# A change to a kernel

A Trainium2 kernel in Tile. Each change is traced through the code before it is run; then its result is given, and at the end why.

## The inputs

From the reference program:

~~~python
D_MODEL = 1024
BATCH = 1
SEQ = 512
DEPTH = 2
N_A = DEPTH // 2
N_B = DEPTH - N_A
PLE_DIM = 256
N_HEADS = 16
HEAD_DIM = 64
ROPE_DIM = 32
QK_DIM = HEAD_DIM + ROPE_DIM
Q_LORA = 384
KV_LORA = 256
MIX_WIDTH = N_HEADS * HEAD_DIM
MLA_IN = Q_LORA + KV_LORA + ROPE_DIM + MIX_WIDTH
SB_IN = 2 * MIX_WIDTH
ROPE_THETA = 10000.0
Q_BLOCK = 128
EPS = 1e-6
kernel_name = "yoco_mla_stickbreaking_hybrid"
_drawn_inputs = setup_inputs
def setup_inputs(seed: int = 0) -> dict:
    key = jax.random.key(seed)
    ks = jax.random.split(key, 24)
    def w(k, shape, fan_in):
        return jax.random.normal(k, shape, jnp.float32) * (fan_in ** -0.5)
    def gain(k, shape):
        return 1.0 + 0.02 * jax.random.normal(k, shape, jnp.float32)
    x = jax.random.normal(ks[0], (BATCH, SEQ, D_MODEL), jnp.float32)
    p = jax.random.normal(ks[1], (DEPTH, BATCH, SEQ, PLE_DIM), jnp.float32)
    offs = jax.random.randint(ks[2], (BATCH, 1), 0, 1024, dtype=jnp.int32)
    positions = offs + jnp.arange(SEQ, dtype=jnp.int32)[None, :]
    return {
        "x": x,
        "p": p,
        "positions": positions,
        "mla_ln_g": gain(ks[3], (N_A, D_MODEL)),
        "mla_w_in": w(ks[4], (N_A, D_MODEL, MLA_IN), D_MODEL),
        "mla_q_norm_g": gain(ks[5], (N_A, Q_LORA)),
        "mla_kv_norm_g": gain(ks[6], (N_A, KV_LORA)),
        "mla_w_q_up": w(ks[7], (N_A, Q_LORA, N_HEADS * QK_DIM), Q_LORA),
        "mla_w_kv_up": w(ks[8], (N_A, KV_LORA, N_HEADS * 2 * HEAD_DIM), KV_LORA),
        "mla_q_head_g": gain(ks[9], (N_A, QK_DIM)),
        "mla_k_head_g": gain(ks[10], (N_A, QK_DIM)),
        "mla_w_out": w(ks[11], (N_A, MIX_WIDTH, D_MODEL), MIX_WIDTH),
        "kv_ln_g": gain(ks[12], (D_MODEL,)),
        "w_kv_shared": w(ks[13], (D_MODEL, 2 * MIX_WIDTH), D_MODEL),
        "sb_ln_g": gain(ks[14], (N_B, D_MODEL)),
        "sb_w_in": w(ks[15], (N_B, D_MODEL, SB_IN), D_MODEL),
        "sb_w_out": w(ks[16], (N_B, MIX_WIDTH, D_MODEL), MIX_WIDTH),
        "ple_w_proj": w(ks[17], (DEPTH, PLE_DIM, D_MODEL), PLE_DIM),
        "ple_w_gate": w(ks[18], (DEPTH, D_MODEL, D_MODEL), D_MODEL),
    }
def setup_inputs(seed=0):
    import zlib
    import numpy as np
    out = dict(_drawn_inputs(seed))
    spreads = {}
    factors = {'mla_ln_g': 8.0,
     'mla_q_norm_g': 8.0,
     'mla_kv_norm_g': 8.0,
     'mla_q_head_g': 8.0,
     'mla_k_head_g': 8.0,
     'kv_ln_g': 8.0,
     'sb_ln_g': 8.0}
    for name, (base, spread) in spreads.items():
        noise = np.random.default_rng([zlib.crc32(name.encode()), seed]).standard_normal(out[name].shape)
        drawn = base * np.exp(spread * noise) if base else spread * noise
        out[name] = __import__('jax').numpy.asarray(drawn.astype(out[name].dtype))
    for name, factor in factors.items():
        out[name] = (out[name] * factor).astype(out[name].dtype)
    return out
~~~

## The kernel

This version passes the check below. Parts that the changes do not touch are left out, as marked.

~~~python
import concourse.bass as bass
from concourse import mybir
from concourse.masks import make_identity
F32 = mybir.dt.float32
F32R = mybir.dt.float32r
BF16 = mybir.dt.bfloat16
I32 = mybir.dt.int32
AF = mybir.ActivationFunctionType
ALU = mybir.AluOpType
AX = mybir.AxisListType
PSUM = bass.MemoryType.PSUM
DRAM = bass.MemoryType.DRAM
P = 128
S = 512
D = 1024
NK = D // P
NT = S // P
NH = 16
HD = 64
RD = 32
QK = HD + RD
QL = 384
KL = 256
GH = 4
NG = NH // GH
EPS = 1e-6
NEG = -1.0e30
NCOL = 29
C_LN, C_QN, C_KVN, C_KVLN, C_SBLN = 0, 8, 11, 13, 21
INV_FREQ = [1.0, 0.5623413324356079, 0.3162277638912201, 0.17782793939113617, 0.10000000149011612,
# ... lines 31 to 33 left out
PTC = 1664
def _two_pi_parts():
    import math
    rest = 2.0 * math.pi
    parts = []
    for _ in range(2):
        e = math.floor(math.log2(abs(rest)))
        q = 2.0 ** (e - 11)
        c = round(rest / q) * q
        parts.append(c)
        rest -= c
    parts.append(rest)
    return parts
def f32(ap):
    return ap.bitcast(F32)
def trunk_kernel(tc, A):
    from contextlib import ExitStack
    with ExitStack() as ctx:
        Trunk(ctx, tc, A).run()
class Trunk:
    def __init__(self, ctx, tc, A):
        self.tc, self.nc, self.A = tc, tc.nc, A
        self.cp = ctx.enter_context(tc.tile_pool(name="cp", bufs=1))
        self.sp = ctx.enter_context(tc.tile_pool(name="sp", bufs=1))
        self.pp = ctx.enter_context(tc.tile_pool(name="pp", bufs=1, space=PSUM))
        self.dp = ctx.enter_context(tc.tile_pool(name="dp", bufs=1, space=DRAM))
        self.n = 0
    BUFS = {"A": 8, "B": 10, "qk": 12, "gate": 8, "v": 2, "f": 7, "e": 4, "ws": 3, "wh": 2, "wl": 2, "R": 1,
            "sm": 16, "smg": 2, "g": 3, "s": 2, "t": 2, "o": 1}
    def t(self, shape, dt, tag):
        self.n += 1
        return self.sp.tile(shape, dt, tag=tag, name=f"{tag}{self.n}", bufs=self.BUFS[tag])
    def ps(self, shape, tag):
        self.n += 1
        return self.pp.tile(shape, F32, tag=tag, name=f"{tag}{self.n}", bufs=self.BUFS[tag])
    def const(self, shape, dt, name):
        return self.cp.tile(shape, dt, tag=name, name=name)
    def mm3(self, ps, wh, wl, xh, xl, first, last):
        mm = self.nc.tensor.matmul
        mm(ps, lhsT=wh, rhs=xl, start=first, stop=False)
        mm(ps, lhsT=wh, rhs=xh, start=False, stop=False)
        mm(ps, lhsT=wl, rhs=xh, start=False, stop=last)
    def split_w(self, src, shape, lo_engine=None):
        nc = self.nc
        wh = self.t(shape, F32R, "wh")
        wl = self.t(shape, F32R, "wl")
        nc.scalar.copy(out=wh, in_=src)
        (lo_engine or nc.gpsimd).tensor_tensor(out=wl, in0=src, in1=f32(wh), op=ALU.subtract)
        return wh, wl
    def load_w(self, src, shape):
        ws = self.t(shape, F32, "ws")
        self.nc.sync.dma_start(out=ws, in_=src)
        return ws
    def split_act(self, src, tag, scale=None, lo_engine=None):
        nc = self.nc
        if tag == "A":
            pair = self.t([P, 2, S], F32R, tag)
            hi, lo = pair[:, 0], pair[:, 1]
        else:
            hi, lo = [self.t([P, S], F32R, x) for x in ((tag, tag) if isinstance(tag, str) else tag)]
        if scale is None:
            nc.scalar.copy(out=hi, in_=src)
            (lo_engine or nc.vector).tensor_tensor(out=lo, in0=src, in1=f32(hi), op=ALU.subtract)
        else:
            nc.scalar.activation(hi, src, AF.Copy, scale=scale)
            nc.vector.scalar_tensor_tensor(out=lo, in0=src, scalar=scale, in1=f32(hi), op0=ALU.mult, op1=ALU.subtract)
        return hi, lo
    def gemm(self, w_dram, acts, evac, gain=None):
        for m in range(w_dram.shape[0]):
            self.gemm_chunk(w_dram[m], m, acts, evac, gain)
    def gemm_chunk(self, w_dram, m, acts, evac, gain=None):
        nc = self.nc
        nk = len(acts)
        ws = self.load_w(w_dram, [P, nk, P])
        lo_engine = None
        if gain is not None:
            nc.gpsimd.tensor_tensor(out=ws, in0=ws, in1=gain.unsqueeze(2).to_broadcast((P, nk, P)), op=ALU.mult)
            lo_engine = nc.vector
        wh, wl = self.split_w(ws, [P, nk, P], lo_engine)
        ps = self.ps([P, S], "g")
        for k in range(nk):
            xh, xl = acts[k]
            self.mm3(ps, wh[:, k], wl[:, k], xh, xl, k == 0, k == nk - 1)
        evac(m, ps)
    def row_of(self, col):
        nc = self.nc
        ps = self.ps([P, S], "o")
        for t in range(NT):
            nc.tensor.matmul(ps[:, t * P:(t + 1) * P], lhsT=col[:, t:t + 1].to_broadcast((P, P)), rhs=self.ident,
                             start=True, stop=True)
        r = self.t([P, S], F32, "R")
        nc.scalar.copy(out=r, in_=ps)
        return r
    def setup(self):
        nc, A = self.nc, self.A
        self.ident = self.const([P, P], F32, "ident")
        make_identity(nc, self.ident)
        self.identb = self.const([P, P], BF16, "identb")
        nc.vector.tensor_copy(out=self.identb, in_=self.ident)
        self.ones = self.const([P, P], F32, "ones")
        nc.vector.memset(self.ones, 1.0)
        self.mhalf = self.const([P, 1], F32, "mhalf")
        nc.vector.memset(self.mhalf, -0.5)
        self.mask = self.const([P, S], F32, "mask")
        nc.gpsimd.memset(self.mask, 0.0)
        nc.gpsimd.affine_select(out=self.mask[:, S - P:S], in_=self.mask[:, S - P:S], pattern=[[-1, P]],
                                compare_op=ALU.is_ge, fill=NEG, base=0, channel_multiplier=1)
        self.maskb = self.const([P, P], BF16, "maskb")
        nc.gpsimd.memset(self.maskb, 0.0)
        nc.gpsimd.affine_select(out=self.maskb, in_=self.maskb, pattern=[[-1, P]],
                                compare_op=ALU.is_ge, fill=NEG, base=-1, channel_multiplier=1)
        self.pt = []
        for i in range(2):
            pair = []
            for nm in "hl":
                t = self.const([P, PTC], F32R, f"pt{nm}{i}")
                nc.vector.memset(f32(t[:, 3 * 384 + 256:3 * 384 + 384]), 0.0)
                pair.append(t)
            self.pt.append(pair)
    def load_small(self):
        nc, A = self.nc, self.A
        self.hg = self.const([QK, 2], F32, "hg")
        nc.sync.dma_start(out=self.hg, in_=A["head_cols"])
        self.grow = self.const([P, 2 * RD], F32, "grow")
        nc.sync.dma_start(out=self.grow, in_=A["rope_gains"].to_broadcast((P, 2 * RD)))
        self.pos = self.const([P, NT], I32, "pos")
        nc.sync.dma_start(out=self.pos, in_=A["positions"])
    def rope_tables(self):
        nc = self.nc
        v = nc.vector
        H = RD // 2
        shp = [P, NT, H]
        inv = self.const([P, H], F32, "inv")
        for i, f in enumerate(INV_FREQ):
            nc.gpsimd.memset(inv[:, i:i + 1], f)
        posf = self.const([P, NT], F32, "posf")
        v.tensor_copy(out=posf, in_=self.pos)
        r = self.const(shp, F32, "ang")
        v.tensor_tensor(out=r, in0=posf.unsqueeze(2).to_broadcast(shp), in1=inv.unsqueeze(1).to_broadcast(shp),
                        op=ALU.mult)
        magic = 1.5 * 2.0 ** 23
        k = self.const(shp, F32, "turn")
        kh = self.const(shp, F32, "turnh")
        v.tensor_scalar(out=k, in0=r, scalar1=0.15915494309189535, scalar2=magic, op0=ALU.mult, op1=ALU.add)
        v.tensor_scalar(out=k, in0=k, scalar1=-magic, scalar2=None, op0=ALU.add)
        v.tensor_scalar(out=kh, in0=k, scalar1=1.0 / 2048, scalar2=magic, op0=ALU.mult, op1=ALU.add)
        v.tensor_scalar(out=kh, in0=kh, scalar1=-magic, scalar2=2048.0, op0=ALU.add, op1=ALU.mult)
        v.tensor_tensor(out=k, in0=k, in1=kh, op=ALU.subtract)
        for c in _two_pi_parts():
            for q in (kh, k):
                v.scalar_tensor_tensor(out=r, in0=q, scalar=-c, in1=r, op0=ALU.mult, op1=ALU.add)
        lim = 3.1415925
        v.tensor_scalar(out=r, in0=r, scalar1=lim, scalar2=-lim, op0=ALU.min, op1=ALU.max)
        cos, sin = k, kh
        nc.scalar.activation(sin, r, AF.Sin)
        v.scalar_tensor_tensor(out=r, in0=r, scalar=-1.0, in1=r, op0=ALU.mult, op1=ALU.max)
        v.tensor_scalar(out=r, in0=r, scalar1=-1.0, scalar2=1.5707963267948966, op0=ALU.mult, op1=ALU.add)
        nc.scalar.activation(cos, r, AF.Sin)
        self.tabs = []
        for i in range(2):
            ct = self.const([P, NT, RD], F32, f"ct{i}")
            st = self.const([P, NT, RD], F32, f"st{i}")
            g1 = self.grow[:, i * RD:i * RD + H].unsqueeze(1).to_broadcast(shp)
            g2 = self.grow[:, i * RD + H:(i + 1) * RD].unsqueeze(1).to_broadcast(shp)
            v.tensor_tensor(out=ct[:, :, 0:H], in0=cos, in1=g1, op=ALU.mult)
            v.tensor_tensor(out=ct[:, :, H:RD], in0=cos, in1=g2, op=ALU.mult)
            v.scalar_tensor_tensor(out=st[:, :, 0:H], in0=sin, scalar=-1.0, in1=g2, op0=ALU.mult, op1=ALU.mult)
            v.tensor_tensor(out=st[:, :, H:RD], in0=sin, in1=g1, op=ALU.mult)
            self.tabs.append((ct, st))
    def rope(self, out, x, ct, st):
        nc = self.nc
        H = RD // 2
        t1 = self.t(list(x.shape), F32, "f")
        if len(x.shape) == 4:
            ct, st = [a.unsqueeze(2).to_broadcast(x.shape) for a in (ct, st)]
        lo, hi = [(slice(None),) * (len(x.shape) - 1) + (q,) for q in (slice(0, H), slice(H, RD))]
        nc.gpsimd.tensor_tensor(out=t1[lo], in0=x[hi], in1=st[lo], op=ALU.mult)
        nc.gpsimd.tensor_tensor(out=t1[hi], in0=x[lo], in1=st[hi], op=ALU.mult)
        nc.gpsimd.tensor_tensor(out=out, in0=x, in1=ct, op=ALU.mult)
        nc.gpsimd.tensor_tensor(out=out, in0=out, in1=t1, op=ALU.add)
    def mla_in(self):
        nc, A = self.nc, self.A
        gc = self.const([P, NCOL], F32, "gc")
        self.gc = gc
        nc.sync.dma_start(out=gc, in_=A["gain_cols"])
        MC = (QL + KL) // P
        acc = [self.ps([P, S], "g") for _ in range(3)] + [self.ps([P, S], "s") for _ in range(2)]
        xacts = []
        sqx = self.t([P, S], F32, "f")
        for k in range(NK):
            xs = self.t([P, S], F32, "f")
            nc.sync.dma_start(out=xs, in_=A["xT"][k])
            ws = self.load_w(A["w_c"][k], [P, QL + KL])
            if k == 0:
                wr = self.const([P, NK, RD], F32, "wr")
                wrh = self.const([P, NK, RD], F32R, "wrh")
                wrl = self.const([P, NK, RD], F32R, "wrl")
            xh, xl = self.split_act(xs, "A", scale=gc[:, C_LN + k:C_LN + k + 1])
            xacts.append((xh, xl))
            wh, wl = self.split_w(ws, [P, QL + KL])
            for m in range(MC):
                self.mm3(acc[m], wh[:, m * P:(m + 1) * P], wl[:, m * P:(m + 1) * P], xh, xl, k == 0, k == NK - 1)
            if k == 0:
                nc.scalar.activation(sqx, xs, AF.Square)
            else:
                sq = self.t([P, S], F32, "f")
                nc.scalar.activation(sq, xs, AF.Square)
                nc.gpsimd.tensor_tensor(out=sqx, in0=sqx, in1=sq, op=ALU.add)
        self.xacts = xacts
        nc.sync.dma_start(out=wr, in_=A["w_r"])
        self.load_small()
        sqs = []
        lats = []
        for m in range(MC):
            lats.append(self.split_act(acc[m], "B", scale=gc[:, C_QN + m:C_QN + m + 1]))
            if m in (0, QL // P):
                sq = self.t([P, S], F32, "f")
                nc.scalar.activation(sq, acc[m], AF.Square)
                sqs.append(sq)
            else:
                s2 = self.t([P, S], F32, "f")
                nc.scalar.activation(s2, acc[m], AF.Square)
# ... lines 256 to 266 left out
        vx, vq, vkv, exx, euq, t0, skv2, krc = [w[:, i] for i in range(8)]
        v.tensor_scalar(out=vx, in0=st[:, 0], scalar1=1.0 / D, scalar2=EPS, op0=ALU.mult, op1=ALU.add)
        v.tensor_scalar(out=exx, in0=vx, scalar1=EPS, scalar2=None, op0=ALU.mult)
        v.scalar_tensor_tensor(out=vq, in0=st[:, 1], scalar=1.0 / QL, in1=exx, op0=ALU.mult, op1=ALU.add)
        v.scalar_tensor_tensor(out=vkv, in0=st[:, 2], scalar=1.0 / KL, in1=exx, op0=ALU.mult, op1=ALU.add)
        v.tensor_scalar(out=euq, in0=vq, scalar1=EPS, scalar2=None, op0=ALU.mult)
        self.euq = euq
        sx = self.const([P, 2, NT], F32, "sxkv")
        nc.gpsimd.tensor_tensor(out=sx[:, 0], in0=vx, in1=self.mhalf.to_broadcast((P, NT)), op=ALU.pow)
        nc.gpsimd.tensor_tensor(out=sx[:, 1], in0=vkv, in1=self.mhalf.to_broadcast((P, NT)), op=ALU.pow)
        self.sx, self.skv = sx[:, 0], sx[:, 1]
        v.scalar_tensor_tensor(out=skv2, in0=self.skv, scalar=1.0 / QK, in1=self.skv, op0=ALU.mult, op1=ALU.mult)
        self.skv2 = skv2
        self.R1 = self.row_of(self.sx)
        self.krw = (wr, wrh, wrl, t0, krc)
        hs = self.const([QK, 1], F32, "hs")
        nc.vector.memset(hs, QK ** -0.5)
        nc.vector.scalar_tensor_tensor(out=hs[0:HD], in0=self.hg[0:HD, 0:1], scalar=QK ** -0.5,
                                       in1=self.hg[0:HD, 1:2], op0=ALU.mult, op1=ALU.mult)
        self.hs = hs
    def k_rope(self):
        nc, v = self.nc, self.nc.vector
        wr, wrh, wrl, t0, krc = self.krw
        nc.scalar.copy(out=wrh, in_=wr)
        v.tensor_tensor(out=wrl, in0=wr, in1=f32(wrh), op=ALU.subtract)
        kt = self.ps([RD, S], "t")
        for k in range(NK):
            xh, xl = self.xacts[k]
            self.mm3(kt, wrh[:, k], wrl[:, k], xh, xl, k == 0, k == NK - 1)
        krt = self.t([RD, S], F32, "f")
        nc.scalar.copy(out=krt, in_=kt)
        kps = self.ps([P, NT, RD], "t")
        for t in range(NT):
            nc.tensor.transpose(kps[:, t], krt[:, t * P:(t + 1) * P], self.ident[0:RD, 0:RD])
        kr = self.const([P, NT, RD], F32, "kr")
        v.tensor_copy(out=kr, in_=kps)
        ksq = self.t([P, NT, RD], F32, "f")
        v.tensor_tensor(out=ksq, in0=kr, in1=kr, op=ALU.mult)
        v.tensor_reduce(t0, ksq, axis=AX.X, op=ALU.add)
        v.tensor_tensor(out=krc, in0=self.sx, in1=self.sx, op=ALU.mult)
        v.scalar_tensor_tensor(out=krc, in0=krc, scalar=1.0 / QK, in1=t0, op0=ALU.mult, op1=ALU.mult)
        v.tensor_scalar(out=krc, in0=krc, scalar1=EPS, scalar2=None, op0=ALU.add)
        self.krc = krc
        self.rope_tables()
        self.krot = self.const([P, NT, RD], F32, "krot")
        self.rope(self.krot, kr, *self.tabs[1])
    def gate_evac(self, R):
        nc = self.nc
        def evac(m, ps):
            g = self.t([P, S], F32, "gate")
            nc.vector.tensor_tensor(out=g, in0=ps, in1=R, op=ALU.mult)
            sg = self.t([P, S], F32, "f")
            nc.scalar.activation(sg, g, AF.Sigmoid)
            nc.gpsimd.tensor_tensor(out=g, in0=g, in1=sg, op=ALU.mult)
            self.gates[m] = g
        return evac
    def mla_group(self, g, res):
        nc, A, v = self.nc, self.A, self.nc.vector
        wq = self.load_w(A["w_q"][g], [P, 3, GH * QK])
        wqh, wql = self.split_w(wq, [P, 3, GH * QK])
        qn = [self.t([P, 2, GH, QK], F32, "A") for _ in range(2)]
        sm = self.t([P, 8, NT * GH], F32, "smg")
        ssq, uq, rq, ssk, uk, rk, fa, fb = [sm[:, i] for i in range(8)]
        for t in range(NT):
            ts = slice(t * P, (t + 1) * P)
            ps = self.ps([P, GH * QK], "g")
            for k in range(3):
                ch, cl = self.cq[k]
                self.mm3(ps, ch[:, ts], cl[:, ts], wqh[:, k], wql[:, k], k == 0, k == 2)
            sq = self.t([P, GH, QK], F32, "f")
            nc.scalar.activation(sq, ps, AF.Square)
            nc.scalar.copy(out=qn[t // 2][:, t % 2], in_=ps)
            v.tensor_reduce(ssq[:, t * GH:(t + 1) * GH], sq, axis=AX.X, op=ALU.add)
            if t == 1:
                yield
        b4 = lambda a: a.unsqueeze(2).to_broadcast((P, NT, GH))
        r4 = lambda a: a.rearrange("p (t h) -> p t h", t=NT)
        v.scalar_tensor_tensor(out=r4(uq), in0=r4(ssq), scalar=1.0 / QK, in1=b4(self.euq), op0=ALU.mult, op1=ALU.add)
        nc.gpsimd.tensor_tensor(out=rq, in0=uq, in1=self.mhalf.to_broadcast((P, NT * GH)), op=ALU.pow)
        for i, q in enumerate(qn):
            qa = q.rearrange("p t h d -> p (t h) d")
            n = 2 * GH
            v.tensor_tensor(out=qa, in0=qa, in1=rq[:, i * n:(i + 1) * n].unsqueeze(2).to_broadcast((P, n, QK)),
                            op=ALU.mult)
            self.rope(q[:, :, :, HD:QK], q[:, :, :, HD:QK], *[x[:, 2 * i:2 * i + 2] for x in self.tabs[0]])
        yield
        wk = self.load_w(A["w_kv"][g], [P, 2, 2 * GH * HD])
        wkh, wkl = self.split_w(wk, [P, 2, 2 * GH * HD])
        kn = [self.t([P, 2, GH, QK], F32, "A") for _ in range(2)]
        V = self.t([P, NT, GH, 2 * HD], F32R, "v")
        for t in range(NT):
            ts = slice(t * P, (t + 1) * P)
            ps = self.ps([P, 2, GH, HD], "g")
            for k in range(2):
                ch, cl = self.ckv[k]
                self.mm3(ps, ch[:, ts], cl[:, ts], wkh[:, k], wkl[:, k], k == 0, k == 1)
            sq = self.t([P, GH, HD], F32, "f")
            nc.scalar.activation(sq, ps[:, 0], AF.Square)
            nc.scalar.copy(out=kn[t // 2][:, t % 2, :, 0:HD], in_=ps[:, 0])
            v.tensor_reduce(ssk[:, t * GH:(t + 1) * GH], sq, axis=AX.X, op=ALU.add)
            self.v_evac(V[:, t], ps[:, 1], self.skv[:, t:t + 1])
            if t == 1:
                yield
        v.tensor_tensor(out=r4(uk), in0=r4(ssk), in1=b4(self.skv2), op=ALU.mult)
        v.tensor_tensor(out=r4(uk), in0=r4(uk), in1=b4(self.krc), op=ALU.add)
        nc.gpsimd.tensor_tensor(out=rk, in0=uk, in1=self.mhalf.to_broadcast((P, NT * GH)), op=ALU.pow)
        v.tensor_tensor(out=r4(fa), in0=r4(rk), in1=b4(self.skv), op=ALU.mult)
        v.tensor_tensor(out=r4(fb), in0=r4(rk), in1=b4(self.sx), op=ALU.mult)
        for i, k in enumerate(kn):
            ka = k.rearrange("p t h d -> p (t h) d")
            n = 2 * GH
            v.tensor_tensor(out=ka[:, :, 0:HD], in0=ka[:, :, 0:HD],
                            in1=fa[:, i * n:(i + 1) * n].unsqueeze(2).to_broadcast((P, n, HD)), op=ALU.mult)
            v.tensor_tensor(out=k[:, :, :, HD:QK],
                            in0=self.krot[:, 2 * i:2 * i + 2].unsqueeze(2).to_broadcast((P, 2, GH, RD)),
                            in1=r4(fb)[:, 2 * i:2 * i + 2].unsqueeze(3).to_broadcast((P, 2, GH, RD)), op=ALU.mult)
        res[:] = [qn, kn, V]
    def v_evac(self, V, ps, scale):
        nc = self.nc
        hi, lo, src = V[:, :, 0:HD], V[:, :, HD:2 * HD], ps
        nc.scalar.activation(hi, src, AF.Copy, scale=scale)
        nc.vector.scalar_tensor_tensor(out=lo, in0=src, scalar=scale, in1=f32(hi), op0=ALU.mult, op1=ALU.subtract)
    def head_t(self, src, hh, scale):
        nc = self.nc
        ps = self.ps([QK, S], "t")
        for t in range(NT):
            nc.tensor.transpose(ps[:, t * P:(t + 1) * P], src[t // 2][:, t % 2, hh], self.ident)
        hi = self.t([QK, S], F32R, "qk")
        lo = self.t([QK, S], F32R, "qk")
        if scale is None:
            nc.scalar.copy(out=hi, in_=ps)
            nc.vector.tensor_tensor(out=lo, in0=ps, in1=f32(hi), op=ALU.subtract)
        else:
            nc.scalar.activation(hi, ps, AF.Copy, scale=scale)
            nc.vector.scalar_tensor_tensor(out=lo, in0=ps, scalar=scale, in1=f32(hi), op0=ALU.mult, op1=ALU.subtract)
        return hi, lo
    def pt_evac(self, h, j, e):
        nc = self.nc
        pt = self.pt[h % 2]
        ps = self.ps([P, j + 1, P], "t")
        for c in range(j + 1):
            nc.tensor.transpose(ps[:, c], e[:, c * P:(c + 1) * P], self.ident)
        views = [bass.AP(x.tensor, x[:, j * P:(j + 1) * P].offset, [list(x.ap[0]), [384, j + 1], [1, P]]) for x in pt]
        nc.scalar.copy(out=views[0], in_=ps)
        nc.vector.tensor_tensor(out=views[1], in0=ps, in1=f32(views[0]), op=ALU.subtract)
    def av(self, h, V):
        nc = self.nc
        pt = self.pt[h % 2]
        hh = h % GH
        ps = self.ps([P, S], "o")
        for c in range(NT):
            q0 = min(c, NT - 2) * P
            for i, x in enumerate(pt):
                nc.tensor.matmul(ps[:, q0:S], lhsT=V[:, c, hh], rhs=x[:, c * 384 + q0:c * 384 + S],
                                 start=(c == 0 and i == 0), stop=(c == NT - 1 and i == 1))
        main, rest = (slice(0, HD), slice(HD, P)) if h % 2 == 0 else (slice(HD, P), slice(0, HD))
        if h % 2 == 0:
            self.opair = self.t([P, S], F32, "f")
        tmp = self.opair
        nc.scalar.copy(out=tmp[main], in_=ps[rest])
        nc.vector.tensor_tensor(out=tmp[main], in0=ps[main], in1=tmp[main], op=ALU.add)
        if h % 2 == 1:
            g = self.gates[h // 2]
            nc.gpsimd.tensor_tensor(out=g, in0=g, in1=tmp, op=ALU.mult)
    def mla_prep(self, h, qn, kn, V):
        hh = h % GH
        return self.head_t(qn, hh, self.hs) + self.head_t(kn, hh, None) + (V,)
    def mla_front(self, j, qh, ql, kh, kl, V):
        nc, v = self.nc, self.nc.vector
        n = (j + 1) * P
        nn = max(n, 2 * P)
        js = slice(j * P, n)
        ps = self.ps([P, S], "s")
        self.mm3(ps[:, 0:nn], qh[:, js], ql[:, js], kh[:, 0:nn], kl[:, 0:nn], True, True)
        e = self.t([P, S], F32, "e")
        st = self.t([P, 4], F32, "sm")
# ... lines 443 to 450 left out
    def sb_group(self, g, res):
        nc, A, v = self.nc, self.A, self.nc.vector
        ks, qs = {}, {}
        def k_evac(m, ps):
            kr = self.t([P, S], F32, "f")
            v.tensor_tensor(out=kr, in0=ps, in1=self.R2, op=ALU.mult)
            a = self.t([P, S], F32R, "B")
            b = self.t([P, S], F32R, "B")
            lo, hi = slice(0, HD), slice(HD, P)
            nc.scalar.copy(out=a[lo], in_=kr[lo])
            nc.scalar.copy(out=b[hi], in_=kr[hi])
            v.tensor_tensor(out=a[hi], in0=kr[lo], in1=f32(a[lo]), op=ALU.subtract)
            v.tensor_tensor(out=b[lo], in0=kr[hi], in1=f32(b[hi]), op=ALU.subtract)
            ks[2 * m], ks[2 * m + 1] = a, b
        def q_evac(m, ps):
            qr = self.t([P, S], F32, "f")
            v.tensor_tensor(out=qr, in0=ps, in1=self.R2, op=ALU.mult)
            for i, own in enumerate((slice(0, HD), slice(HD, P))):
                oth = slice(HD, P) if i == 0 else slice(0, HD)
                a = self.t([P, S], F32R, "qk")
                b = self.t([P, S], F32R, "qk")
                nc.scalar.copy(out=a[own], in_=qr[own])
                nc.scalar.copy(out=a[oth], in_=qr[own])
                v.tensor_tensor(out=b[own], in0=qr[own], in1=f32(a[own]), op=ALU.subtract)
                v.tensor_tensor(out=b[oth], in0=qr[own], in1=f32(a[own]), op=ALU.subtract)
                qs[2 * m + i] = (a, b)
        gkv = self.gc[:, C_KVLN:C_KVLN + NK]
        gsb = self.gc[:, C_SBLN:C_SBLN + NK]
        for m in (2 * g, 2 * g + 1):
            self.gemm_chunk(A["w_k"][m], m, self.x2, k_evac, gkv)
            yield
        for m in (2 * g, 2 * g + 1):
            self.gemm_chunk(A["w_sq"][m], m, self.x2, q_evac, gsb)
            yield
        V = self.t([P, NT, GH, 2 * HD], F32R, "v")
        halves = []
        for i in range(2):
            src = self.load_w(A["w_v"][g, i], [P, NK // 2, GH * HD])
            gk = self.gc[:, C_KVLN + i * 4:C_KVLN + i * 4 + 4].unsqueeze(2).to_broadcast((P, 4, GH * HD))
            nc.gpsimd.tensor_tensor(out=src, in0=src, in1=gk, op=ALU.mult)
            halves.append(self.split_w(src, [P, 4, GH * HD], nc.vector))
        for t in range(NT):
            ts = slice(t * P, (t + 1) * P)
            ps = self.ps([P, GH, HD], "g")
            for k in range(NK):
                xh, xl = self.x2[k]
                wh, wl = halves[k // 4]
                self.mm3(ps, xh[:, ts], xl[:, ts], wh[:, k % 4], wl[:, k % 4], k == 0, k == NK - 1)
            self.v_evac(V[:, t], ps, self.r2[:, t:t + 1])
            if t == 1:
                yield
        for m in (2 * g, 2 * g + 1):
            yield
            self.gemm_chunk(A["w_sg"][m], m, self.x2, self.gate_evac(self.R2), gsb)
        res[:] = [qs, ks, V]
    def sb_prep(self, h, qs, ks, V):
        return qs[h] + (ks[h], V)
    def sb_front(self, j, qa, qb, k, V):
        nc, v = self.nc, self.nc.vector
        n = (j + 1) * P
        nn = max(n, 2 * P)
        js = slice(j * P, n)
        ps = self.ps([P, S], "s")
        nc.tensor.matmul(ps[:, 0:nn], lhsT=qa[:, js], rhs=k[:, 0:nn], start=True, stop=False)
        nc.tensor.matmul(ps[:, 0:nn], lhsT=qb[:, js], rhs=k[:, 0:nn], start=False, stop=False)
        nc.tensor.matmul(ps[:, js], lhsT=self.identb, rhs=self.maskb, start=False, stop=True)
        om = self.t([P, S + 8], F32, "e")
# ... lines 518 to 524 left out
        return b
    def pp_gemm(self, i):
        nc, A = self.nc, self.A
        pacts = []
        for k in range(2):
            ps = self.t([P, S], F32, "f")
            nc.sync.dma_start(out=ps, in_=A["pT"][i, k])
            pacts.append(self.split_act(ps, "B"))
        self.ppt = [None] * NK
        big = self.t([P, NK // 2, S], F32, "v")
        for half in range(2):
            wh, wl = self.split_w(self.load_w(A["w_pp"][i, half], [P, 4, 2, P]), [P, 4, 2, P])
            for mc in range(4):
                ps = self.ps([P, S], "g")
                for k in range(2):
                    xh, xl = pacts[k]
                    self.mm3(ps, wh[:, mc, k], wl[:, mc, k], xh, xl, k == 0, k == 1)
                o = self.t([P, S], F32, "B") if half == 0 else big[:, mc]
                nc.scalar.copy(out=o, in_=ps)
                self.ppt[half * 4 + mc] = o
    def out_ple(self, i, w_out, resid, w_gate, finish):
        nc, A, v = self.nc, self.A, self.nc.vector
        x1 = [None] * NK
        def evac(m, ps):
            xs = self.t([P, S], F32, "f")
            nc.sync.dma_start(out=xs, in_=resid[m])
            v.tensor_tensor(out=xs, in0=ps, in1=xs, op=ALU.add)
            x1[m] = self.split_act(xs, "qk" if m < 6 else "B")
        self.gemm(w_out, self.og, evac)
        def evac2(m, ps):
            g = self.t([P, S], F32, "f")
            nc.scalar.activation(g, ps, AF.Sigmoid)
            nc.gpsimd.tensor_tensor(out=g, in0=g, in1=self.ppt[m], op=ALU.mult)
            v.tensor_tensor(out=g, in0=g, in1=f32(x1[m][0]), op=ALU.add)
            v.tensor_tensor(out=g, in0=g, in1=f32(x1[m][1]), op=ALU.add)
            finish(m, g)
        self.gemm(w_gate, x1, evac2)
    def layer(self, group, units, prep, front, prep_lead, lead, av_lag):
        grps, heads, es = {}, {}, {}
        NS = NH * NT
        GS = GH * NT
        gens = []
        for g in range(NG):
            grps[g] = []
            gens.append(group(g, grps[g]))
        for _ in gens[0]:
            pass
        done = [0] * NG
        for i in range(-prep_lead, NS + lead + av_lag):
            ip = i + prep_lead
            if ip < NS:
                g = ip // GS + 1
                if g < NG:
                    while done[g] * GS < units * (ip % GS + 1):
                        next(gens[g], None)
                        done[g] += 1
                if ip % NT == 0:
                    if ip % GS == 0:
                        for _ in gens[ip // GS]:
                            pass
                    heads[ip // NT] = prep(ip // NT, *grps[ip // GS])
            if 0 <= i < NS:
                es[i] = front(i % NT, *heads[i // NT])
            b = i - lead
            if 0 <= b < NS:
                self.pt_evac(b // NT, b % NT, es.pop(b))
            c = b - av_lag
            if 0 <= c < NS and c % NT == NT - 1:
                self.av(c // NT, heads[c // NT][-1])
        for i in range(NK):
            self.og[i] = self.split_act(self.gates[i], "A")
    def run(self):
        nc, A, v = self.nc, self.A, self.nc.vector
        self.setup()
        self.mla_in()
        self.gates = [None] * NK
        self.og = [None] * NK
        for m in range(NK):
            self.gemm_chunk(A["w_g"][m], m, self.xacts, self.gate_evac(self.R1))
            if m == 1:
                self.k_rope()
        self.layer(self.mla_group, 4, self.mla_prep, self.mla_front, 3, 2, 1)
        self.pp_gemm(0)
        x2d = self.dp.tile([NK, P, S], F32, tag="x2d", name="x2d")
        self.x2 = [None] * NK
        sqx = self.t([P, S], F32, "f")
        def fin0(m, x):
            nc.sync.dma_start(out=x2d[m], in_=x)
            self.x2[m] = self.split_act(x, "A")
            if m == 0:
                nc.scalar.activation(sqx, x, AF.Square)
            else:
                sq = self.t([P, S], F32, "f")
                nc.scalar.activation(sq, x, AF.Square)
                nc.gpsimd.tensor_tensor(out=sqx, in0=sqx, in1=sq, op=ALU.add)
        self.out_ple(0, A["w_o"][0], A["xT"], A["w_pg"][0], fin0)
        sps = self.ps([P, NT], "o")
        for t in range(NT):
            nc.tensor.matmul(sps[:, t:t + 1], lhsT=sqx[:, t * P:(t + 1) * P], rhs=self.ones[:, 0:1],
                             start=True, stop=True)
        r2 = self.const([P, NT], F32, "r2")
        v.tensor_scalar(out=r2, in0=sps, scalar1=1.0 / D, scalar2=EPS, op0=ALU.mult, op1=ALU.add)
        nc.gpsimd.tensor_tensor(out=r2, in0=r2, in1=self.mhalf.to_broadcast((P, NT)), op=ALU.pow)
        self.r2 = r2
        self.R2 = self.row_of(r2)
        self.gates = [None] * NK
        self.og = [None] * NK
        self.layer(self.sb_group, 8, self.sb_prep, self.sb_front, 2, 1, 1)
        self.pp_gemm(1)
        def fin1(m, x):
            nc.sync.dma_start(out=A["out"][m], in_=x)
        self.out_ple(1, A["w_o"][1], x2d, A["w_pg"][1], fin1)
def pack(inp):
# ... lines 638 to 640 left out
    def wst(w):
        k, m = w.shape
        return c(w.reshape(k // P, P, m // P, P).transpose(2, 1, 0, 3))
    def cols(g):
        return g.reshape(-1, P).T
# ... lines 646 to 668 left out
def kernel(**inputs):
# ... lines 670 to 675 left out
    A = {}
    for n, a in arrays.items():
        A[n] = nc.dram_tensor(f"in_{n}", a.shape, mybir.dt.from_np(a.dtype), kind="ExternalInput").ap()
    A["out"] = nc.dram_tensor("out", [NK, P, S], F32, kind="ExternalOutput").ap()
# ... lines 680 to 685 left out
~~~

## The check

Each version is built for the chip and then run in the instruction-level simulator with its race detector on. The run must end, and the outputs must be finite and agree with the reference within bounds. A version can fail by a data race, a semaphore race, a deadlock, NaN or inf, wrong values, a read of memory that it has not written, or a refusal by the build. The simulator fills memory that was never written with NaN and refuses most reads of bytes that still belong to an earlier tile. Tile gives a tile its slot at its first write; tiles of one tag take their slots in the order in which the code first writes them, while other ready work may be reordered; a deadlock over slots is found when the kernel is built.

## Change 1, to the kernel above

~~~diff
--- before.py
+++ after.py
@@ -58,7 +58,7 @@
         self.pp = ctx.enter_context(tc.tile_pool(name="pp", bufs=1, space=PSUM))
         self.dp = ctx.enter_context(tc.tile_pool(name="dp", bufs=1, space=DRAM))
         self.n = 0
-    BUFS = {"A": 8, "B": 10, "qk": 12, "gate": 8, "v": 2, "f": 7, "e": 4, "ws": 3, "wh": 2, "wl": 2, "R": 1,
+    BUFS = {"A": 8, "B": 10, "qk": 8, "hat": 6, "gate": 8, "v": 2, "f": 6, "e": 4, "ws": 3, "wh": 2, "wl": 2, "R": 1,
             "sm": 16, "smg": 2, "g": 3, "s": 2, "t": 2, "o": 1}
     def t(self, shape, dt, tag):
         self.n += 1
@@ -75,10 +75,11 @@
         mm(ps, lhsT=wl, rhs=xh, start=False, stop=last)
     def split_w(self, src, shape, lo_engine=None):
         nc = self.nc
+        lo_engine = lo_engine or self.lo_engine
         wh = self.t(shape, F32R, "wh")
         wl = self.t(shape, F32R, "wl")
         nc.scalar.copy(out=wh, in_=src)
-        (lo_engine or nc.gpsimd).tensor_tensor(out=wl, in0=src, in1=f32(wh), op=ALU.subtract)
+        lo_engine.tensor_tensor(out=wl, in0=src, in1=f32(wh), op=ALU.subtract)
         return wh, wl
     def load_w(self, src, shape):
         ws = self.t(shape, F32, "ws")
@@ -134,7 +135,7 @@
         nc.vector.memset(self.ones, 1.0)
         self.mhalf = self.const([P, 1], F32, "mhalf")
         nc.vector.memset(self.mhalf, -0.5)
-        self.mask = self.const([P, S], F32, "mask")
+        self.mask = self.const([P, S], BF16, "mask")
         nc.gpsimd.memset(self.mask, 0.0)
         nc.gpsimd.affine_select(out=self.mask[:, S - P:S], in_=self.mask[:, S - P:S], pattern=[[-1, P]],
                                 compare_op=ALU.is_ge, fill=NEG, base=0, channel_multiplier=1)
@@ -224,10 +225,6 @@
             xs = self.t([P, S], F32, "f")
             nc.sync.dma_start(out=xs, in_=A["xT"][k])
             ws = self.load_w(A["w_c"][k], [P, QL + KL])
-            if k == 0:
-                wr = self.const([P, NK, RD], F32, "wr")
-                wrh = self.const([P, NK, RD], F32R, "wrh")
-                wrl = self.const([P, NK, RD], F32R, "wrl")
             xh, xl = self.split_act(xs, "A", scale=gc[:, C_LN + k:C_LN + k + 1])
             xacts.append((xh, xl))
             wh, wl = self.split_w(ws, [P, QL + KL])
@@ -240,7 +237,6 @@
                 nc.scalar.activation(sq, xs, AF.Square)
                 nc.gpsimd.tensor_tensor(out=sqx, in0=sqx, in1=sq, op=ALU.add)
         self.xacts = xacts
-        nc.sync.dma_start(out=wr, in_=A["w_r"])
         self.load_small()
         sqs = []
         lats = []
@@ -278,7 +274,7 @@
         v.scalar_tensor_tensor(out=skv2, in0=self.skv, scalar=1.0 / QK, in1=self.skv, op0=ALU.mult, op1=ALU.mult)
         self.skv2 = skv2
         self.R1 = self.row_of(self.sx)
-        self.krw = (wr, wrh, wrl, t0, krc)
+        self.krw = (t0, krc)
         hs = self.const([QK, 1], F32, "hs")
         nc.vector.memset(hs, QK ** -0.5)
         nc.vector.scalar_tensor_tensor(out=hs[0:HD], in0=self.hg[0:HD, 0:1], scalar=QK ** -0.5,
@@ -286,9 +282,8 @@
         self.hs = hs
     def k_rope(self):
         nc, v = self.nc, self.nc.vector
-        wr, wrh, wrl, t0, krc = self.krw
-        nc.scalar.copy(out=wrh, in_=wr)
-        v.tensor_tensor(out=wrl, in0=wr, in1=f32(wrh), op=ALU.subtract)
+        t0, krc = self.krw
+        wrh, wrl = self.split_w(self.load_w(self.A["w_r"], [P, NK, RD]), [P, NK, RD])
         kt = self.ps([RD, S], "t")
         for k in range(NK):
             xh, xl = self.xacts[k]
@@ -310,21 +305,26 @@
         self.rope_tables()
         self.krot = self.const([P, NT, RD], F32, "krot")
         self.rope(self.krot, kr, *self.tabs[1])
-    def gate_evac(self, R):
-        nc = self.nc
+    def gate_raw(self, R, tag):
         def evac(m, ps):
-            g = self.t([P, S], F32, "gate")
-            nc.vector.tensor_tensor(out=g, in0=ps, in1=R, op=ALU.mult)
-            sg = self.t([P, S], F32, "f")
-            nc.scalar.activation(sg, g, AF.Sigmoid)
-            nc.gpsimd.tensor_tensor(out=g, in0=g, in1=sg, op=ALU.mult)
+            g = self.t([P, S], F32, tag)
+            self.nc.vector.tensor_tensor(out=g, in0=ps, in1=R, op=ALU.mult)
             self.gates[m] = g
         return evac
+    def silu(self, m):
+        nc = self.nc
+        sg = self.t([P, S], F32, "f")
+        nc.scalar.activation(sg, self.gates[m], AF.Sigmoid)
+        nc.gpsimd.tensor_tensor(out=self.gates[m], in0=self.gates[m], in1=sg, op=ALU.mult)
+    def gated(self, m):
+        o = self.outs[m]
+        self.nc.gpsimd.tensor_tensor(out=o, in0=o, in1=self.gates[m], op=ALU.mult)
+        self.og[m] = self.split_act(o, "A")
     def mla_group(self, g, res):
         nc, A, v = self.nc, self.A, self.nc.vector
         wq = self.load_w(A["w_q"][g], [P, 3, GH * QK])
         wqh, wql = self.split_w(wq, [P, 3, GH * QK])
-        qn = [self.t([P, 2, GH, QK], F32, "A") for _ in range(2)]
+        qn = [self.t([P, NT, 2, QK], F32, "hat") for _ in range(2)]
         sm = self.t([P, 8, NT * GH], F32, "smg")
         ssq, uq, rq, ssk, uk, rk, fa, fb = [sm[:, i] for i in range(8)]
         for t in range(NT):
@@ -335,7 +335,8 @@
                 self.mm3(ps, ch[:, ts], cl[:, ts], wqh[:, k], wql[:, k], k == 0, k == 2)
             sq = self.t([P, GH, QK], F32, "f")
             nc.scalar.activation(sq, ps, AF.Square)
-            nc.scalar.copy(out=qn[t // 2][:, t % 2], in_=ps)
+            for i in range(2):
+                nc.scalar.copy(out=qn[i][:, t].rearrange("p h d -> p (h d)"), in_=ps[:, 2 * i * QK:2 * (i + 1) * QK])
             v.tensor_reduce(ssq[:, t * GH:(t + 1) * GH], sq, axis=AX.X, op=ALU.add)
             if t == 1:
                 yield
@@ -344,15 +345,13 @@
         v.scalar_tensor_tensor(out=r4(uq), in0=r4(ssq), scalar=1.0 / QK, in1=b4(self.euq), op0=ALU.mult, op1=ALU.add)
         nc.gpsimd.tensor_tensor(out=rq, in0=uq, in1=self.mhalf.to_broadcast((P, NT * GH)), op=ALU.pow)
         for i, q in enumerate(qn):
-            qa = q.rearrange("p t h d -> p (t h) d")
-            n = 2 * GH
-            v.tensor_tensor(out=qa, in0=qa, in1=rq[:, i * n:(i + 1) * n].unsqueeze(2).to_broadcast((P, n, QK)),
+            v.tensor_tensor(out=q, in0=q, in1=r4(rq)[:, :, 2 * i:2 * i + 2].unsqueeze(3).to_broadcast((P, NT, 2, QK)),
                             op=ALU.mult)
-            self.rope(q[:, :, :, HD:QK], q[:, :, :, HD:QK], *[x[:, 2 * i:2 * i + 2] for x in self.tabs[0]])
+            self.rope(q[:, :, :, HD:QK], q[:, :, :, HD:QK], *self.tabs[0])
         yield
         wk = self.load_w(A["w_kv"][g], [P, 2, 2 * GH * HD])
         wkh, wkl = self.split_w(wk, [P, 2, 2 * GH * HD])
-        kn = [self.t([P, 2, GH, QK], F32, "A") for _ in range(2)]
+        kn = [self.t([P, NT, 2, QK], F32, "hat") for _ in range(2)]
         V = self.t([P, NT, GH, 2 * HD], F32R, "v")
         for t in range(NT):
             ts = slice(t * P, (t + 1) * P)
@@ -362,7 +361,8 @@
                 self.mm3(ps, ch[:, ts], cl[:, ts], wkh[:, k], wkl[:, k], k == 0, k == 1)
             sq = self.t([P, GH, HD], F32, "f")
             nc.scalar.activation(sq, ps[:, 0], AF.Square)
-            nc.scalar.copy(out=kn[t // 2][:, t % 2, :, 0:HD], in_=ps[:, 0])
+            for i in range(2):
+                nc.scalar.copy(out=kn[i][:, t, :, 0:HD], in_=ps[:, 0, 2 * i:2 * i + 2])
             v.tensor_reduce(ssk[:, t * GH:(t + 1) * GH], sq, axis=AX.X, op=ALU.add)
             self.v_evac(V[:, t], ps[:, 1], self.skv[:, t:t + 1])
             if t == 1:
@@ -373,13 +373,11 @@
         v.tensor_tensor(out=r4(fa), in0=r4(rk), in1=b4(self.skv), op=ALU.mult)
         v.tensor_tensor(out=r4(fb), in0=r4(rk), in1=b4(self.sx), op=ALU.mult)
         for i, k in enumerate(kn):
-            ka = k.rearrange("p t h d -> p (t h) d")
-            n = 2 * GH
-            v.tensor_tensor(out=ka[:, :, 0:HD], in0=ka[:, :, 0:HD],
-                            in1=fa[:, i * n:(i + 1) * n].unsqueeze(2).to_broadcast((P, n, HD)), op=ALU.mult)
-            v.tensor_tensor(out=k[:, :, :, HD:QK],
-                            in0=self.krot[:, 2 * i:2 * i + 2].unsqueeze(2).to_broadcast((P, 2, GH, RD)),
-                            in1=r4(fb)[:, 2 * i:2 * i + 2].unsqueeze(3).to_broadcast((P, 2, GH, RD)), op=ALU.mult)
+            hs = slice(2 * i, 2 * i + 2)
+            v.tensor_tensor(out=k[:, :, :, 0:HD], in0=k[:, :, :, 0:HD],
+                            in1=r4(fa)[:, :, hs].unsqueeze(3).to_broadcast((P, NT, 2, HD)), op=ALU.mult)
+            v.tensor_tensor(out=k[:, :, :, HD:QK], in0=self.krot.unsqueeze(2).to_broadcast((P, NT, 2, RD)),
+                            in1=r4(fb)[:, :, hs].unsqueeze(3).to_broadcast((P, NT, 2, RD)), op=ALU.mult)
         res[:] = [qn, kn, V]
     def v_evac(self, V, ps, scale):
         nc = self.nc
@@ -390,7 +388,7 @@
         nc = self.nc
         ps = self.ps([QK, S], "t")
         for t in range(NT):
-            nc.tensor.transpose(ps[:, t * P:(t + 1) * P], src[t // 2][:, t % 2, hh], self.ident)
+            nc.tensor.transpose(ps[:, t * P:(t + 1) * P], src[hh // 2][:, t, hh % 2], self.ident)
         hi = self.t([QK, S], F32R, "qk")
         lo = self.t([QK, S], F32R, "qk")
         if scale is None:
@@ -421,13 +419,10 @@
                                  start=(c == 0 and i == 0), stop=(c == NT - 1 and i == 1))
         main, rest = (slice(0, HD), slice(HD, P)) if h % 2 == 0 else (slice(HD, P), slice(0, HD))
         if h % 2 == 0:
-            self.opair = self.t([P, S], F32, "f")
-        tmp = self.opair
+            self.outs[h // 2] = self.t([P, S], F32, self.out_tag)
+        tmp = self.outs[h // 2]
         nc.scalar.copy(out=tmp[main], in_=ps[rest])
         nc.vector.tensor_tensor(out=tmp[main], in0=ps[main], in1=tmp[main], op=ALU.add)
-        if h % 2 == 1:
-            g = self.gates[h // 2]
-            nc.gpsimd.tensor_tensor(out=g, in0=g, in1=tmp, op=ALU.mult)
     def mla_prep(self, h, qn, kn, V):
         hh = h % GH
         return self.head_t(qn, hh, self.hs) + self.head_t(kn, hh, None) + (V,)
@@ -468,7 +463,7 @@
             for i, own in enumerate((slice(0, HD), slice(HD, P))):
                 oth = slice(HD, P) if i == 0 else slice(0, HD)
                 a = self.t([P, S], F32R, "qk")
-                b = self.t([P, S], F32R, "qk")
+                b = self.t([P, S], F32R, "hat")
                 nc.scalar.copy(out=a[own], in_=qr[own])
                 nc.scalar.copy(out=a[oth], in_=qr[own])
                 v.tensor_tensor(out=b[own], in0=qr[own], in1=f32(a[own]), op=ALU.subtract)
@@ -499,9 +494,6 @@
             self.v_evac(V[:, t], ps, self.r2[:, t:t + 1])
             if t == 1:
                 yield
-        for m in (2 * g, 2 * g + 1):
-            yield
-            self.gemm_chunk(A["w_sg"][m], m, self.x2, self.gate_evac(self.R2), gsb)
         res[:] = [qs, ks, V]
     def sb_prep(self, h, qs, ks, V):
         return qs[h] + (ks[h], V)
@@ -542,6 +534,8 @@
                 o = self.t([P, S], F32, "B") if half == 0 else big[:, mc]
                 nc.scalar.copy(out=o, in_=ps)
                 self.ppt[half * 4 + mc] = o
+                if mc % 2:
+                    yield
     def out_ple(self, i, w_out, resid, w_gate, finish):
         nc, A, v = self.nc, self.A, self.nc.vector
         x1 = [None] * NK
@@ -549,7 +543,8 @@
             xs = self.t([P, S], F32, "f")
             nc.sync.dma_start(out=xs, in_=resid[m])
             v.tensor_tensor(out=xs, in0=ps, in1=xs, op=ALU.add)
-            x1[m] = self.split_act(xs, "qk" if m < 6 else "B")
+            x1[m] = self.split_act(xs, ("qk", "gate"))
+        self.lo_engine = v
         self.gemm(w_out, self.og, evac)
         def evac2(m, ps):
             g = self.t([P, S], F32, "f")
@@ -559,30 +554,24 @@
             v.tensor_tensor(out=g, in0=g, in1=f32(x1[m][1]), op=ALU.add)
             finish(m, g)
         self.gemm(w_gate, x1, evac2)
-    def layer(self, group, units, prep, front, prep_lead, lead, av_lag):
-        grps, heads, es = {}, {}, {}
+    def layer(self, windows, prep, front, pair, prep_lead, lead, av_lag):
+        heads, es = {}, {}
         NS = NH * NT
         GS = GH * NT
-        gens = []
-        for g in range(NG):
-            grps[g] = []
-            gens.append(group(g, grps[g]))
-        for _ in gens[0]:
-            pass
         done = [0] * NG
         for i in range(-prep_lead, NS + lead + av_lag):
             ip = i + prep_lead
             if ip < NS:
-                g = ip // GS + 1
-                if g < NG:
-                    while done[g] * GS < units * (ip % GS + 1):
-                        next(gens[g], None)
-                        done[g] += 1
+                g = ip // GS
                 if ip % NT == 0:
-                    if ip % GS == 0:
-                        for _ in gens[ip // GS]:
-                            pass
-                    heads[ip // NT] = prep(ip // NT, *grps[ip // GS])
+                    heads[ip // NT] = prep(ip // NT, *self.groups[g])
+                n, gen = windows[g]
+                while done[g] * GS < n * (ip % GS + 1):
+                    next(gen, None)
+                    done[g] += 1
+                if ip % GS == GS - 1:
+                    for _ in gen:
+                        pass
             if 0 <= i < NS:
                 es[i] = front(i % NT, *heads[i // NT])
             b = i - lead
@@ -590,21 +579,43 @@
                 self.pt_evac(b // NT, b % NT, es.pop(b))
             c = b - av_lag
             if 0 <= c < NS and c % NT == NT - 1:
-                self.av(c // NT, heads[c // NT][-1])
-        for i in range(NK):
-            self.og[i] = self.split_act(self.gates[i], "A")
+                h = c // NT
+                self.av(h, heads[h][-1])
+                if h % 2:
+                    pair(h // 2)
+    def chain(self, *parts):
+        for p in parts:
+            if callable(p):
+                p()
+                yield
+            else:
+                yield from p
     def run(self):
         nc, A, v = self.nc, self.A, self.nc.vector
+        self.lo_engine = nc.gpsimd
         self.setup()
         self.mla_in()
-        self.gates = [None] * NK
-        self.og = [None] * NK
-        for m in range(NK):
-            self.gemm_chunk(A["w_g"][m], m, self.xacts, self.gate_evac(self.R1))
-            if m == 1:
-                self.k_rope()
-        self.layer(self.mla_group, 4, self.mla_prep, self.mla_front, 3, 2, 1)
-        self.pp_gemm(0)
+        self.gates, self.outs, self.og = [[None] * NK for _ in range(3)]
+        self.groups = [[] for _ in range(NG)]
+        self.out_tag = "f"
+        def gate1(m, act):
+            self.gemm_chunk(A["w_g"][m], m, self.xacts, self.gate_raw(self.R1, "gate"))
+            if act:
+                self.silu(m)
+        def silus():
+            for m in range(4, NK):
+                self.silu(m)
+        grp = lambda g: self.mla_group(g, self.groups[g])
+        self.k_rope()
+        for _ in grp(0):
+            pass
+        for m in range(4):
+            gate1(m, True)
+        windows = [(6, self.chain(grp(1), lambda: gate1(4, False), lambda: gate1(5, False))),
+                   (7, self.chain(grp(2), lambda: gate1(6, False), lambda: gate1(7, False), silus)),
+                   (4, self.chain(grp(3))),
+                   (4, self.pp_gemm(0))]
+        self.layer(windows, self.mla_prep, self.mla_front, self.gated, 3, 2, 1)
         x2d = self.dp.tile([NK, P, S], F32, tag="x2d", name="x2d")
         self.x2 = [None] * NK
         sqx = self.t([P, S], F32, "f")
@@ -627,10 +638,30 @@
         nc.gpsimd.tensor_tensor(out=r2, in0=r2, in1=self.mhalf.to_broadcast((P, NT)), op=ALU.pow)
         self.r2 = r2
         self.R2 = self.row_of(r2)
-        self.gates = [None] * NK
-        self.og = [None] * NK
-        self.layer(self.sb_group, 8, self.sb_prep, self.sb_front, 2, 1, 1)
-        self.pp_gemm(1)
+        self.gates, self.outs, self.og = [[None] * NK for _ in range(3)]
+        self.groups = [[] for _ in range(NG)]
+        self.out_tag = "gate"
+        gsb = self.gc[:, C_SBLN:C_SBLN + NK]
+        def gate2(m):
+            def f():
+                self.gemm_chunk(A["w_sg"][m], m, self.x2, self.gate_raw(self.R2, "f"), gsb)
+                self.silu(m)
+                if m in ready:
+                    self.gated(m)
+            return f
+        ready = set()
+        def pair2(m):
+            ready.add(m)
+            if self.gates[m] is not None:
+                self.gated(m)
+        grp = lambda g: self.sb_group(g, self.groups[g])
+        for _ in grp(0):
+            pass
+        windows = [(6, grp(1)),
+                   (7, self.chain(grp(2), gate2(0))),
+                   (8, self.chain(grp(3), gate2(1), gate2(2))),
+                   (9, self.chain(*[gate2(m) for m in range(3, NK)], self.pp_gemm(1)))]
+        self.layer(windows, self.sb_prep, self.sb_front, pair2, 2, 1, 1)
         def fin1(m, x):
             nc.sync.dma_start(out=A["out"][m], in_=x)
         self.out_ple(1, A["w_o"][1], x2d, A["w_pg"][1], fin1)
~~~

### Trace

1. Diff in order.
- BUFS: qk 12→8, new hat 6, f 7→6.
- split_w: default engine comes from `self.lo_engine`.
- mask: F32→BF16.
- w_r: three constants removed; k_rope loads it through ws/wh/wl.
- gate_evac becomes gate_raw, silu and gated. gated writes og (tag A).
- mla_group: qn/kn become [P, NT, 2, QK] in hat, one per head pair. head_t is reindexed.
- av: output goes to `self.outs`, tag `out_tag`.
- sb q_evac: `b` moves to hat. The gate chunks leave sb_group.
- pp_gemm yields. x1 uses ("qk", "gate").
- layer and run: windows, chain, pair callback.

2. Names. `self.lo_engine = nc.gpsimd` precedes setup and mla_in; out_ple later sets vector, and both engines may do an SBUF subtract. `self.krw = (t0, krc)` is unpacked as two. `load_w(self.A["w_r"], [P, NK, RD])` writes ws before split_w reads it. `groups`, `outs`, `og` and `out_tag` are set before each layer. `ready` is bound before any gate2 body runs. chain calls callables and delegates to generators. No name is read unset.

3. Shapes. ssq index is t*4+h. `r4(rq)[:, :, 2*i:2*i+2]` gives [P,4,2], broadcast to [P,4,2,96], matching q. The q copy takes ps columns 0:192 and 192:384, heads 0,1 and 2,3. The k copy takes ps[:,0,0:2] and [2:4]. Rope gets [P,4,2,32] with full tables; krot is [P,4,32]. head_t for hh=3 reads src[1][:, t, 1], which is head 3. Each element is written before its transpose: k 0:64 by copy, 64:96 by the krot multiply.

4. Does SBUF fit? Bytes per partition: A 8*4096=32768; B 20480; qk 16384; hat 6*3072=18432; gate 16384; v 16384; f 12288; e 4*2080=8320; ws 3*4608=13824; wh and wl 9216 each; R 2048; sm 512; smg 1024. Sum 177280.
Constants: pt 4*6656=26624; ident, identb, ones 1280; mask and maskb 1280; ct/st 2048; kr and krot 1024; angles 768; small ones about 860. Sum about 33890. Total about 211170 against about 208 KiB, the usable SBUF the Trainium skill gives. The change adds 8192-1024-3072=4096. It fits by roughly 1.7 KB; unprinted constants in mla_in are estimated at under 200 bytes.

5. Is slot tag A circular in layer 1? All 8 slots hold xacts until gate1(7). pair(0) asks for og[0] earlier. Window 1 has n=7: call 5, gate1(7), runs when 64<7(q+1), q=9, so i=22. By then av has run through head 3, so outs[0] and outs[1] hold two of six f slots. gate1(7) needs ws, wh, wl, g, gate (8 slots for 8 gates), none waiting on og. Held og copies let other ready work pass. No cycle.

6. hat in layer 1. Group 0 takes 4, group 1 qn takes 2. kn of group 1 is in call 3 at 32<6(q+1), q=5, after prep of head 1 at ip=4, the last reader of the first qn and kn. In window 1, kn comes at q=4, ip=20, where prep(5) runs first in the same iteration. The last group uses q=8. Every wait points backwards.

7. v in layer 1. V of group 2 is first written at ip=20, i=17, while av(3), which frees V of group 0, is at c=15, i=18. Is that a cycle? The pending v_evac hold two of three g banks. The next g request is call 4, q=6, i=19. av(3) needs o, pt and outs[1], already allocated at av(2); fronts use s, e and sm. Nothing there waits on g or V2, so av(3) runs and frees the slot, given that reordering is allowed.

8. qk with 8: two MLA heads. prep(h+2) is at i=4h+5, after head h's last front at 4h+3.

9. Layer 2 hat. Group 1's last q chunk is call 4: 48<6(q+1), q=8, i=6. Head 7's `b` wants head 1's slot, read until front 7. That write holds one f; fronts 6 and 7 need neither hat nor g. Window 1: call 4 at q=6, i=20, head 11 waits for front 23. Call 5 at i=23 takes two g banks; it needs no third before front 23. Both resolve.

10. Layer 2 A and f. x2 fills A until gate2(7), window 3 call 5, q=7, i=53. All og wait for it, with outs in the eight gate slots. Gate tiles sit in f: `gated` multiplies and frees them when ready. gate2(5) at i=49 precedes pair 5 slightly; gates 6 and 7 wait for pairs 6 and 7. At most three of six f slots stay held, so gate2(7) proceeds. Each m is gated once: gate2 tests `ready`, pair2 tests `gates[m]`.

11. pp_gemm. Layer 1: B is free after grp(3); `big` is written at q=8, i=53, after av(11) at i=50. Layer 2: at call 7, i=56, B holds ks of heads 14 and 15, 4 pacts and 4 outputs, exactly 10. `big` at q=12, i=58, follows av(11) at i=49. x1 takes 8 qk and 8 gate; heads and outs are finished, since og was read from them before w_out.

12. Moved reads. Layer 1 silu of gates 4–7 is at window 1 call 6, i=24; pair(4) comes after i=40. Prep of each group follows `for _ in gen` at ip%16==15, so groups are full. cq/ckv last until grp(3).

13. Mask. The mla_front lines using it are left out. -1e30 is representable in bf16 and zero exact; the memset and affine_select match those of maskb.

14. Weighing. No certain fault appears. The riskiest access is the og write to tag A ahead of the last xacts or x2 reader; gate1(7) and gate2(7) need nothing from og, which closes it. Remaining doubt is the thin space margin, the early V2 write and the hidden mask use. A pass is forecast.

Verdict before the run: it passes the check (chance of passing: 77 in 100).

### Result

The version passed the check.

## Why change 1 passed

A near version read memory that it had not written, or went out of bounds:

~~~text
RuntimeError: Attempt to read data for sbuf tensor gate1164_5921 (id: 811) accessed memory that's potentially conflicting with
  - gate699_3306 (line 65, 
~~~

From that version to this one:

~~~diff
--- before.py
+++ after.py
@@ -647,8 +647,10 @@
                 self.gemm_chunk(A["w_sg"][m], m, self.x2, self.gate_raw(self.R2, "f"), gsb)
                 self.silu(m)
-                if self.outs[m] is not None:
+                if m in ready:
                     self.gated(m)
             return f
+        ready = set()
         def pair2(m):
+            ready.add(m)
             if self.gates[m] is not None:
                 self.gated(m)
~~~

The most fragile point is layer 2's choice of when to gate. `av` creates `self.outs[h // 2]` at an even head and writes only `tmp[main]`, partitions 0 to 63. The odd head writes 64 to 127, and only then does `pair` run. With lead 1 and lag 1, `av(h)` runs at i = 4h+5.

`gate2(5)` is the third call of the last window: 32 < 9(r+1) first holds at r=3, so ip=51 and i=49. `av(10)` ran at i=45. `av(11)` also falls at i=49, but after the window call in that iteration. So `outs[5]` exists half written.

The near version's `if self.outs[m] is not None` is true there, and `gated(5)` reads all 128 partitions. The upper half still belongs to the slot's earlier tile. This matches the message's read of one `gate` tile conflicting with an older `gate` tile. The message does not name the tile by m, but the differing lines first change what is read at `gate2(5)`, so it is `outs[5]`. The near version would later gate m=5 again in `pair2` (not run).

Here `if m in ready` is false at that moment, because `ready.add(m)` is reached only through `pair(h // 2)` under `if h % 2`. `pair2(5)` then gates it once. The other m are safe under either test: 0 to 4 are complete, and 6 and 7 have no `outs` yet at i=51 and 53. The deciding rule, that most reads of bytes that still belong to an earlier tile are refused, comes from the check and the message.

On a chip. No chip run of this version is shown, and a pass in the simulator leaves that open.

The trace in hindsight. The forecast was right. Step 10 came closest: it placed `gate2(5)` at i=49 just before pair 5 and cited `ready` and `gates[m]`. It used them only to show single gating. It never noted that `av` creates `outs[m]` a head before the tile is complete, and step 14 named the og write to tag A as the riskiest access instead. Recounted: pool bytes 177280, net growth 4096, `gate1(7)` at i=22, `gate2(7)` at i=53, ten B tiles at i=56. Step 4 estimated unprinted constants, and step 13 left the mask's use in `mla_front` open. The pass settles the space fit, the slot orders and that mask use for this build and simulator run only.

To carry over. When a deferred step tests whether a buffer exists, check that the test means fully written: if one unit creates the tile and a later unit fills the rest, find any trigger that lands between them, using the order of calls inside one iteration.
